# A change to a kernel

A Trainium2 kernel in raw Bass. Each change is traced through the code before it is run; then its result is given, and at the end why.

## The inputs

From the reference program:

~~~python
D_MODEL = 1024
BATCH = 1
SEQ = 512
DEPTH = 1
DEC_BATCH = 8
DEC_SEQ = 8
PAST_LEN = 2048
PAGE_SIZE = 128
POOL_WIDTH = D_MODEL // 4
POOL_WINDOWS = (2, 4, 8, 16)
POOL_GROUP = POOL_WIDTH // len(POOL_WINDOWS)
POOL_HIST = max(POOL_WINDOWS) - 1
HEAD_DIM = 64
NSA_WIDTH = D_MODEL - POOL_WIDTH
N_HEADS = NSA_WIDTH // HEAD_DIM
GQA_GROUP = 4
KV_HEADS = N_HEADS // GQA_GROUP
KV_WIDTH = KV_HEADS * HEAD_DIM
CMP_BLOCK = 32
CMP_STRIDE = 16
CMP_HID = 2 * HEAD_DIM
SEL_BLOCK = 64
N_SEL = 16
WINDOW = 512
N_BRANCH = 3
Q_BLOCK = 128
IN_WIDTH = 2 * POOL_WIDTH + 2 * NSA_WIDTH + N_BRANCH * 2 * KV_WIDTH + N_BRANCH * N_HEADS
EPS = 1e-6
NEG = -1e30
FORCE = 1e4
kernel_name = 'hymba_pool_nsa_decoder_step'
_drawn_inputs = setup_inputs
def setup_inputs(seed: int = 0) -> dict:
    key = jax.random.key(seed)
    ks = jax.random.split(key, 24)
    n_pages = PAST_LEN // PAGE_SIZE
    n_used = DEC_BATCH * n_pages
    n_phys = n_used + n_used // 4
    win_len = min(WINDOW, PAST_LEN)
    f32 = jnp.float32
    nrm = lambda k, shape, s=1.0: jax.random.normal(k, shape, f32) * s
    page_table = jax.random.permutation(ks[0], n_phys)[:n_used].reshape(DEC_BATCH, n_pages).astype(jnp.int32)
    return {
        'x_prompt': nrm(ks[1], (BATCH, SEQ, D_MODEL)),
        'x_sample': nrm(ks[2], (DEC_BATCH, DEC_SEQ, D_MODEL)),
        'c_prompt': nrm(ks[3], (BATCH, D_MODEL)),
        'c_sample': nrm(ks[4], (DEC_BATCH, D_MODEL)),
        'cache_cmp_kv': nrm(ks[5], (DEPTH, n_phys, PAGE_SIZE, 2, KV_HEADS, HEAD_DIM)),
        'cache_slc_kv': nrm(ks[6], (DEPTH, n_phys, PAGE_SIZE, 2, KV_HEADS, HEAD_DIM)),
        'state_win_kv': nrm(ks[7], (DEPTH, DEC_BATCH, win_len, 2, KV_HEADS, HEAD_DIM)),
        'state_pool': nrm(ks[8], (DEPTH, DEC_BATCH, POOL_HIST, POOL_WIDTH)),
        'page_table': page_table,
        'norm_w': 1.0 + nrm(ks[9], (DEPTH, D_MODEL), 0.05),
        'w_ada': nrm(ks[10], (DEPTH, D_MODEL, 3 * D_MODEL), 0.5 * D_MODEL ** -0.5),
        'b_ada': nrm(ks[11], (DEPTH, 3 * D_MODEL), 0.02),
        'w_in': nrm(ks[12], (DEPTH, D_MODEL, IN_WIDTH), D_MODEL ** -0.5),
        'pool_w': nrm(ks[13], (DEPTH, len(POOL_WINDOWS), POOL_GROUP, POOL_GROUP), POOL_GROUP ** -0.5),
        'pool_scale': 1.0 + nrm(ks[14], (DEPTH, POOL_WIDTH), 0.1),
        'phi_w1': nrm(ks[15], (DEPTH, CMP_BLOCK, 2, HEAD_DIM, CMP_HID), (CMP_BLOCK * HEAD_DIM) ** -0.5),
        'phi_pe': nrm(ks[16], (DEPTH, CMP_BLOCK, 2, HEAD_DIM), 0.1),
        'phi_w2': nrm(ks[17], (DEPTH, 2, CMP_HID, HEAD_DIM), 1.4 * CMP_HID ** -0.5),
        'gn_pool': 1.0 + nrm(ks[18], (DEPTH, POOL_WIDTH), 0.05),
        'gn_nsa': 1.0 + nrm(ks[19], (DEPTH, NSA_WIDTH), 0.05),
        'w_out': nrm(ks[20], (DEPTH, D_MODEL, D_MODEL), D_MODEL ** -0.5),
        'final_norm': 1.0 + nrm(ks[21], (D_MODEL,), 0.05),
    }
def setup_inputs(seed=0):
    import zlib
    import numpy as np
    out = dict(_drawn_inputs(seed))
    spreads = {}
    factors = {'cache_slc_kv': 2.861, 'pool_scale': 6.357, 'gn_pool': 8.0, 'gn_nsa': 6.854}
    for name, (base, spread) in spreads.items():
        noise = np.random.default_rng([zlib.crc32(name.encode()), seed]).standard_normal(out[name].shape)
        drawn = base * np.exp(spread * noise) if base else spread * noise
        out[name] = __import__('jax').numpy.asarray(drawn.astype(out[name].dtype))
    for name, factor in factors.items():
        out[name] = (out[name] * factor).astype(out[name].dtype)
    return out
~~~

## The kernel

This version passes the check below. Parts that the changes do not touch are left out, as marked.

~~~python
from contextlib import ExitStack
import concourse.bass as bass
from concourse import mybir
from concourse.alu_op_type import AluOpType as ALU
ACT = mybir.ActivationFunctionType
AX = mybir.AxisListType.X
F32 = mybir.dt.float32
BF16 = mybir.dt.bfloat16
I32 = mybir.dt.int32
P = 128
EPS = 1e-6
NEG = -1e30
# ... lines 13 to 15 left out
        self.eng, self.sem, self.n, self.at = eng, sem, 0, None
    def enter(self, turn, per_turn):
        self.before, self.at, self.per_turn, self.n = self.n, turn * per_turn, per_turn, 0
# ... lines 19 to 21 left out
    def done(self, ins, passed=None):
        ins.then_inc(self.sem, 1)
        self.n += 1
        if self.at is None:
            self.eng.wait_ge(self.sem, self.n)
        else:
            self.eng.wait_ge(self.sem, self.at + (self.before + self.n))
        if passed is not None:
            self.eng.sem_inc(passed, 1)
def program(nc, x_prompt, x_sample, c_prompt, c_sample, cache_cmp_kv, cache_slc_kv, state_win_kv, state_pool,
# ... lines 32 to 35 left out
    T, D = x_prompt.shape[1:]
    DB, TS = x_sample.shape[:2]
    NS = DB * TS
    n_phys, page, _, G, d = cache_cmp_kv.shape[1:]
    n_pages = page_table.shape[1]
    PAST = n_pages * page
    KV = 2 * G * d
# ... lines 43 to 46 left out
    HID = phi_w1.shape[4]
    SPAN = phi_w1.shape[1]
    ST = SPAN // 2
    KC = D // P
# ... lines 51 to 55 left out
    NSTR = PAST // ST
    NC = NSTR - 1
    PSTR = T // ST
    PC = PSTR - 1
    JP = ST // 2
    NB = DB + 1
    GR = G * R * TS
    SCALE = d ** -0.5
    NSEL = PAST // SB + 1
    KEEP = 16
    assert NSEL - 1 > KEEP and SB // ST * (NSEL - 1) == NSTR and TS <= SB
    POOL_WINDOWS = (2, 4, 8, 16)
    assert PW == 2 * P and HIST == POOL_WINDOWS[-1] - 1
# ... lines 69 to 74 stand in the diff
            return ctx.enter_context(nc.semaphore(name))
        def at(name, shape, offset, dtype=F32):
            return nc.alloc_sbuf_tensor_at(name, shape, dtype, offset=offset)
        top = -(-nc.sbuf_base // 64) * 64
        def region(nbytes):
            nonlocal top
            start = top
            top += -(-nbytes // 32) * 32
            assert top <= nc.sbuf_usable_end, top
# ... lines 84 to 103 left out
        NVEC = 3 * KC + KC + KC + 4 * SPAN // 4
        vec_t = own("vec_t", [P, NVEC])
        ada_t = own("ada_t", [P, 3 * KC, NB])
        ada_mul = own("ada_mul", [P, KC, NB])
# ... lines 108 to 111 left out
        stride_f = own("stride_f", [P, DB + 2])
# ... lines 113 to 122 left out
        CH = 4
        quad_i = own("quad_i", [P, ST // CH, DB], I32)
        R_HT = region(KC * (T + NS) * 4)
# ... lines 126 to 132 left out
        R_X = region(2 * ST * KV * 4)
        R_W = region(2 * KC * 512 * 4)
        hT = at("hT", [P, KC, T + NS], R_HT)
# ... lines 136 to 138 left out
        w1 = at("w1", [P, 2 * JP, 2, HID], R_W1)
        caches = [at(f"cache{u}", [P, ST, KV], R_X + u * ST * KV * 4) for u in range(2)]
# ... lines 141 to 150 left out
        cs_wide = at("cs_wide", [P, KC, SLOT], R_D + 15360 + 12 * D)
# ... lines 152 to 161 left out
        wcols = [at(f"wcols{u}", [P, KC, 512], R_W + u * KC * 512 * 4) for u in range(2)]
# ... lines 163 to 169 left out
        xp = at("xp", [PSTR, ST, KV], R_X)
        xpt = at("xpt", [P, JP, 2 * G, PSTR], R_X + ST * KV * 4)
        hid_p = at("hid_p", [P, 2, G, PC], R_X + ST * KV * 4 + JP * 2 * G * PSTR * 4)
# ... lines 173 to 197 left out
        assert w_at <= R_W + 2 * KC * 512 * 4
# ... lines 199 to 221 left out
        by = []
# ... lines 223 to 239 left out
        NCH = ST // 4 + 1
        kts = [at(f"kts{u}", [P, 2 * G, ST, SQ], (R_D, R_KT)[u]) for u in range(2)]
# ... lines 242 to 256 left out
        part = in_k("part", [GR, 2, 8])
# ... lines 258 to 264 left out
        x_at = R_X + ST * KV * 4 + JP * 2 * G * PSTR * 4 + 1024
        def in_x(name, shape):
# ... lines 267 to 272 left out
            assert x_at <= R_X + 2 * ST * KV * 4
# ... lines 274 to 291 left out
        zw = [at(f"zw{u}", [P, KC, ZW], R_W + (24576, 16384)[u]) for u in range(2)]
        w_o = [at("w_o0", [P, 6, D], R_X), at("w_o1", [P, 2, D], R_W + 24576)]
        mixT = [at(f"mixT{u}", [P, KC, P], R_D + u * 4 * D) for u in range(2)]
        mixed_rows = [at("mixed_rows0", [P, D], R_D + 8 * D), at("mixed_rows1", [P, D], R_KT)]
        y_rows = [at(f"y_rows{u}", [P, D], R_KT + (1 + u) * 4 * D) for u in range(2)]
        gate_bc = at("gate_bc", [NB, D], R_W + 8 * D)
        gate_all = at("gate_all", [P, 2, D], R_W + 16 * D)
        norm_row = at("norm_row", [P, D], R_W)
        x_again = [at(f"x_again{u}", [P, D], R_W1 + (1 + u) * 4 * D) for u in range(2)]
        osq = at("osq", [P, D], R_W + 4 * D)
        assert (DB - 2) % NBUF == 0 and 24 * D <= ST * KV * 4
        ostat = at("ostat", [P, NT + 1, 4], R_W + 12 * D)
# ... lines 304 to 311 stand in the diff
        k = Z_LEAD
        for b in range(DB):
            z_solid.append([k, k + 1] if k % (NT + 1) == NT and k + 1 < NZ else [k])
            k = z_solid[b][-1] + 1
            z_split.append([k] if k < NZ else [])
            k += 1
        assert z_solid[DB - 1] == [NZ - 1]
        MH = H // 2
        units = []
# ... lines 321 to 324 left out
                    for s in range(2):
                        units.append(("full", g, m, t, s))
        NU = len(units)
        full_upto = [sum(1 for x in units[:i + 1] if x[0] == "full") for i in range(NU)]
        cmp_upto = [i + 1 - full_upto[i] for i in range(NU)]
        ps = ctx.enter_context(nc.psum_tensor("ps", [P, 8, 512], F32))
        const_made = sem("const_made")
        pool_own = sem("pool_own")
        pages_made = sem("pages_made")
# ... lines 334 to 340 stand in the diff
        page_cast = sem("page_cast")
        turned_small = sem("turned_small")
        vec_made = sem("vec_made")
        pe_sum = sem("pe_sum")
        pe_rows_made = sem("pe_rows_made")
        pe_bias_made = sem("pe_bias_made")
        strides_made = sem("strides_made")
        cache_in = [sem(f"cache_in{u}") for u in range(2)]
        pairs_turned = [sem(f"pairs_turned{u}") for u in range(2)]
# ... lines 350 to 359 left out
        comp_k_out = sem("comp_k_out")
        comp_v_out = sem("comp_v_out")
# ... lines 362 to 442 left out
        ada_turned = sem("ada_turned")
# ... lines 444 to 462 left out
        def _(pool):
            own_step = Steps(pool, pool_own)
            def gather_cache(b):
                pool.indirect_dma_start(
                    out=caches[b % 2][:].rearrange("p j c -> p (j c)"), out_offset=None, in_=cmp_rows,
                    in_offset=bass.IndirectOffsetOnAxis(ap=stride_i[:, b:b + 1], axis=0),
                ).then_inc(cache_in[b % 2], 16)
# ... lines 470 to 478 left out
            pool.tensor_copy(stride_f[:, DB:DB + 1], stride_i[:, 0:1])
# ... lines 480 to 483 left out
            pool.memset(sel_sum[:], 0.0)
            pool.memset(sel_rep[:], 0.0)
            pool.memset(sel_t[:], 0.0)
            pool.memset(old_mask[:], 0.0)
            pool.memset(causal[:], 0.0)
            pool.memset(cmp_mask[:], 0.0)
            pool.memset(cmp_any[:], 1.0)
            pool.memset(pool_bd[:], 0.0)
            own_step.done(pool.memset(new_mask[:], 0.0))
# ... lines 493 to 500 stand in the diff
            select(sel_seq[:], sel_seq[:], [[-1, NS]], -1, TS, ALU.is_ge, 0.0)
            for r in range(R):
                sums_of = sel_sum[:, 0:G * TS].rearrange("p (g t) -> p g t", t=TS)
                select(sums_of, sums_of, [[-R * TS, G], [-1, TS]], -r * TS, 1, ALU.not_equal, 1.0)
            for k in range(4):
                select(sel_rep[:], sel_rep[:], [[-TS, G], [0, R], [-1, TS]], -k * SQ, 1, ALU.not_equal, 1.0)
            select(sel_t[:], sel_t[:], [[0, G * R], [-1, TS]], 0, 1, ALU.not_equal, 1.0)
            select(causal[:], causal[:], [[-1, P]], 0, 1, ALU.is_ge, NEG)
            select(cmp_mask[:], cmp_mask[:], [[P, NT], [-ST, PC]], -(SPAN - 1), 1, ALU.is_ge, NEG)
# ... lines 510 to 516 left out
            for b in range(2, DB):
                pool.wait_ge(pairs_turned[1], (b - 1) * JP)
                gather_cache(b)
                if b == 3:
                    pool.wait_ge(rstd_made, 1)
                    for t in range(NT + 1):
                        rows = P if t < NT else NS
                        pool.tensor_scalar(x_rows[0:rows, t, :], x_rows[0:rows, t, :], rstd[0:rows, t:t + 1], None, ALU.mult)
                    pool.drain().then_inc(xhat_made, 1)
            def gather_rows(n):
                b, c = divmod(n, ST // CH)
                pool.indirect_dma_start(
                    out=kv_rows[n % NROW][:].rearrange("p j c -> p (j c)"), out_offset=None, in_=slc_rows,
                    in_offset=bass.IndirectOffsetOnAxis(ap=quad_i[:, c, b:b + 1], axis=0),
# ... lines 531 to 537 left out
            for c in range(ST // CH):
                own_step.done(pool.tensor_scalar(quad_i[:, c, :], stride_f[:, 0:DB], float(ST // CH), float(c), ALU.mult, ALU.add))
# ... lines 540 to 542 left out
            own_step.done(pool.tensor_tensor(sums[0][:, :, PAD + 1:], uT[:, :, 1:], uT[:, :, 0:T - 1], ALU.add))
            own_step.done(pool.tensor_tensor(seq_sums[0][:, :, :, 1:], u_seq[:, :, :, 1:],
                                             u_seq[:, :, :, 0:HIST + TS - 1], ALU.add))
            def double(dst, src, parts, m, step):
                pool.tensor_tensor(sums[dst][parts, m, PAD:], sums[src][parts, m, PAD:],
                                   sums[src][parts, m, PAD - step:PAD + T - step], ALU.add)
                first = 2 * step - 1
                own_step.done(pool.tensor_tensor(seq_sums[dst][parts, m, :, first:], seq_sums[src][parts, m, :, first:],
                                                 seq_sums[src][parts, m, :, first - step:HIST + TS - step], ALU.add))
            low, high, whole = slice(0, d), slice(d, P), slice(0, P)
# ... lines 553 to 556 left out
            for n, w in enumerate(POOL_WINDOWS):
                m, parts = n // 2, (low, high)[n % 2]
                a, b = sums[n % 2][parts, m, PAD:], seq_sums[n % 2][parts, m, :, HIST:]
                pool.tensor_scalar(b, b, 1.0 / w, None, ALU.mult)
                own_step.done(pool.tensor_scalar(a, a, 1.0 / w, None, ALU.mult))
            for n in range(len(POOL_WINDOWS)):
                m, parts = n // 2, (low, high)[n % 2]
                a = sums[n % 2][parts, m, PAD:PAD + HIST + 1]
                own_step.done(pool.tensor_tensor(a, a, ramp[parts, m], ALU.mult))
# ... lines 566 to 578 left out
            for j in range(MH * NT):
# ... lines 580 to 584 left out
                own_step.done(pool.tensor_tensor(rows, rows, weighed[j % 2][:, 0].rearrange("p h c -> p (h c)"), ALU.add))
                own_step.done(pool.tensor_tensor(rows, rows, weighed[j % 2][:, 1].rearrange("p h c -> p (h c)"), ALU.add))
                pool.sem_inc(heads_added, 1)
            pool.memset(new_v[2][:], 0.0).then_inc(new_v_zero, 1)
            for n in range(8, DB * ST // CH):
                if n >= NROW:
                    b, c = divmod(n - NROW, ST // CH)
                    pool.wait_ge(pt_used, b * NCH + c + 1)
                gather_rows(n)
        N_STORED = 1 + 2 * (DB + 1) + 1 + 1 + DB + 1
        @block.sync
        def _(sp):
            def store_y(t):
                rows, y = ((P, y_prompt[0, t * P:(t + 1) * P]) if t < NT else
                           (NS, y_sample.rearrange("b t c -> (b t) c")))
                sp.wait_ge(y_made, t + 1)
                sp.dma_start(y, y_rows[t % 2][0:rows]).then_inc(y_stored[t % 2], 16)
            def vec_load(out, in_):
# ... lines 603 to 611 stand in the diff
            r = 0
            for src, n in ((b_ada, 3 * KC), (norm_w, KC), (gn_pool, PW // P), (gn_nsa, NW // P)):
                vec_load(vec[r:r + n, :], src.rearrange("l (n p) -> (l n) p", p=P))
                r += n
            pe_rows = phi_pe.rearrange("l (c j) k d -> k (l c) j d", j=2)
            for k in range(2):
                vec_load(vec[r + k * 2 * JP:r + (k + 1) * 2 * JP, :].rearrange("c (j d) -> c j d", j=2), pe_rows[k])
            sp.dma_start(x_rows[:, 0:NT, :], x_prompt[0].rearrange("(t p) c -> p t c", p=P)).then_inc(x_in, 16)
            sp.dma_start(x_rows[0:NS, NT, :], x_sample.rearrange("b t c -> (b t) c")).then_inc(x_in, 16)
# ... lines 621 to 627 left out
            for n in range(n_ada + len(IN_BLOCKS)):
# ... lines 629 to 642 left out
                if n - n_ada == 3:
                    sp.wait_ge(cmp_stored, 16)
                    sp.dma_start(xp[:].rearrange("p j c -> p (j c)"),
                                 new_cmp_p[0, 0].rearrange("(s j) k g d -> s (j k g d)", j=ST)).then_inc(xp_in, 16)
# ... lines 647 to 722 left out
        def _(pe):
# ... lines 724 to 726 left out
            def turn_vectors():
# ... lines 728 to 730 left out
                for c in range(KC):
# ... lines 732 to 734 left out
                pe0 = 5 * KC
                for c in range(2 * JP):
                    last = pe.matmul(ps[0:2, 3, 0:2 * HID], vec_t[:, pe0 + c:pe0 + 2 * JP + c + 1:2 * JP],
                                     w1[:, c].rearrange("p k h -> p (k h)"), start=(c == 0), stop=(c == 2 * JP - 1))
# ... lines 739 to 744 left out
                last.then_inc(pe_sum, 1)
            def ada_block(n):
                pe.wait_ge(wcols_in[n % 2], 16 * (n // 2 + 1))
                if n >= 2:
                    pe.wait_ge(comp_k_out, 2)
                    pe.wait_ge(comp_v_out, 2)
                    pe.wait_ge(ada_copied, n - 1)
                for c in range(KC):
                    q = c % 4
# ... lines 754 to 765 stand in the diff
                pe.wait_ge(comp_v_out, b + 1)
                if isinstance(b, int) and b == 0:
                    pe.wait_ge(ada_copied, 2)
                pe.matmul(ps[0:d, 6, 0:G * NC], w2[:, 0, :], hid[:, 0].rearrange("p g n -> p (g n)"),
                          start=True, stop=True)
                for g in range(G):
                    last = pe.matmul(ps[0:NC, 7, g * d:(g + 1) * d], hid[:, 1, g, :], w2[:, 1, :],
                                     start=True, stop=True)
                last.then_inc(comp_sum, 1)
            def turn_step(n):
# ... lines 776 to 781 stand in the diff
                    for c in range(KV // P):
                        last = pe.transpose(ps[:, (2 * n + j) % 3, c * P:(c + 1) * P],
                                            caches[b % 2][:, 2 * s + j, c * P:(c + 1) * P], ident[:])
                    last.then_inc(pairs_turned[j], 1)
# ... lines 786 to 791 stand in the diff
                odd, steps = xt[n % NXT][:, :, 1], xd[n % 2]
                for w, bank, x, width in ((w_both[:, s], 4, odd, NCE), (w1[:, s], 3, steps[:, 0], NCE),
                                          (w1[:, JP + s], 5, steps[:, 1], NCE - 1)):
                    if bank != 4:
                        pe.wait_ge(steps_made, 2 * n + (bank - 3) // 2 + 1)
                    if s == 0 and b >= 1:
                        if bank == 3:
                            pe.wait_ge(first_out, b)
                        else:
                            pe.wait_ge(both_out, 2 * b - (bank == 4))
                    for k in range(2):
                        out = ps[:, bank, k * G * NCE:(k + 1) * G * NCE].rearrange("p (g n) -> p g n", g=G)[:, :, 0:width]
                        last = pe.matmul(out, w[:, k, :], x[:, k * G:(k + 1) * G, 0:width], start=(s == 0 and k == 0),
                                         stop=(s == JP - 1), skip_group_check=True)
                    if bank == 5:
                        last.then_inc(pairs_used, 1)
                    elif s == JP - 1:
                        last.then_inc(sum_done, 1)
# ... lines 810 to 816 stand in the diff
                    add_step(n - 1)
            add_step(JP - 1)
            for e in range(2):
                pe.wait_ge(pairs_out[e], JP + 2)
            turn_vectors()
            pe.wait_ge(mix_in, 16 * 6)
            for m in range(PW // P):
                last = pe.transpose(ps[:, 1, m * DB * HIST:(m + 1) * DB * HIST], hist_rows[:, m * P:(m + 1) * P],
                                    ident[0:DB * HIST, 0:DB * HIST])
# ... lines 826 to 841 stand in the diff
                if s == 4:
                    if b == 3:
                        pe.wait_ge(ada_made, 1)
                    second_layer(b - 1)
            add_step(NSTEP - 1)
            for e in range(2):
                pe.wait_ge(pairs_out[e], NSTEP + 2)
            pe.wait_ge(xhat_made, 1)
            for n in range(2 * (NT + 1)):
# ... lines 851 to 867 left out
            def compressed_scores(turn):
# ... lines 869 to 871 left out
                for n in range(half_b):
                    for k in range(2):
                        bank = (turn + k) % 2
                        b = bank * half_b + n
                        for g in range(G):
                            blk, slot = ckeys[g]
                            parts = slice((blk + k) * SQ, (blk + k + 1) * SQ)
# ... lines 879 to 906 left out
            def compress_prompt():
# ... lines 908 to 918 left out
                for c in range(JP):
                    for e in range(2):
                        pe.wait_ge(xp_out[e], c + 1)
                    for k in range(2):
                        for m in range(2):
                            last = pe.matmul(ps[:, hid_p_bank[k], 0:G * PC].rearrange("p (g n) -> p g n", g=G),
                                             w1[:, m * JP + c, k, :], xpt[:, c, k * G:(k + 1) * G, m:m + PC],
# ... lines 926 to 930 left out
            pe.wait_ge(comp_k_out, 1 + DB)
            pe.wait_ge(comp_v_out, 1 + DB)
            for j, (n, turned, col, width, t, what, _) in enumerate(jobs):
# ... lines 934 to 948 left out
                for c in range(KC):
                    flags = dict(start=(c == 0), stop=(c == KC - 1))
# ... lines 951 to 986 left out
            def score(n):
# ... lines 988 to 991 left out
                if kind == "cmp":
                    for mm in range(R // 2):
                        for tt in range(NT):
                            for h in range(2):
                                at0 = (mm * NT + tt) * PCW
                                parts = slice(h * d, (h + 1) * d)
# ... lines 998 to 1000 left out
                else:
                    for h in range(2):
                        parts = slice(h * d, (h + 1) * d)
# ... lines 1004 to 1070 left out
            def open_banks(b):
                k, half = b % half_b, b // half_b
                for a in range(4):
                    pe.matmul(ps[0:GR, a, :], sel_rep[k * SQ:(k + 1) * SQ].rearrange("p g r t -> p (g r t)"),
                              chosen[k * SQ:(k + 1) * SQ, half, a * SQ:(a + 1) * SQ].unsqueeze(1).to_broadcast([SQ, ST, SQ]),
                              start=True, stop=False, skip_group_check=True)
            def gate_steps(k, c0, c1):
# ... lines 1078 to 1083 left out
                for c in range(c0, c1):
                    flags = dict(start=(c == 0), stop=(c == KC - 1))
# ... lines 1086 to 1092 left out
                if c1 == KC:
                    last.then_inc(z_done, 1)
            def tile_scores(b, a, db):
                parts = slice(a * SQ, (a + 1) * SQ)
# ... lines 1097 to 1101 left out
            def window_scores(b, a):
                parts = slice(a * SQ, (a + 1) * SQ)
# ... lines 1104 to 1111 left out
            def sample_scores(b):
# ... lines 1113 to 1127 left out
                new = slice(2 * d, 2 * d + 2 * TS)
                for db in range(2):
                    parts = slice(rb * SQ, (rb + 1) * SQ)
# ... lines 1131 to 1181 left out
            for k in range(Z_LEAD):
                gate_steps(k, 0, KC)
            for b in range(DB):
                sample_scores(b)
                for k in z_solid[b]:
                    gate_steps(k, 0, KC)
# ... lines 1188 to 1197 left out
                else:
                    pe.wait_ge(seq_exp, DB * EXPS)
                    for c in range(KC):
                        last = pe.transpose(ps[0:NB, 3 + c // 4, c % 4 * P:(c % 4 + 1) * P], ada_t[:, 2 * KC + c, :], ident[:])
# ... lines 1202 to 1204 left out
            for t in range(NT + 3):
# ... lines 1206 to 1223 left out
                if t >= 2:
# ... lines 1225 to 1231 left out
                    if n < NT:
                        for half in range(2):
                            for c in range(KC):
                                last = pe.matmul(ps[:, 3 + n % 2 * 2 + half, :], mixT[n % 2][:, c, :],
                                                 w_o[c // 6][:, c % 6, half * 512:(half + 1) * 512], start=(c == 0), stop=(c == KC - 1))
                    else:
                        for c in range(KC):
                            for half in range(2):
                                last = pe.matmul(ps[half * NS:(half + 1) * NS, 3 + n % 2 * 2, :], mixT[n % 2][:, c, 0:NS],
                                                 w_o[c // 6][:, c % 6, half * 512:(half + 1) * 512], start=(c == 0), stop=(c == KC - 1))
# ... lines 1242 to 1249 left out
        def copy_jobs(eng, e, steps):
            copy = eng.copy if e == 0 else eng.tensor_copy
            for j, (n, turned, col, width, t, what, c) in enumerate(jobs):
# ... lines 1253 to 1266 left out
                parts = [(slice(0, P), slice(0, P), 0, width)] if t is None or t < NT else \
                    [(slice(0, NS), slice(side * NS, (side + 1) * NS), side * (width // 2), width // 2) for side in range(2)]
# ... lines 1269 to 1277 left out
                elif turned:
                    m = (c - C_Q) // P
                    eng.tensor_scalar(qT[:, m, HALF:T], bank[:, 0:T - HALF], SCALE, None, ALU.mult)
                    for half in range(2):
                        for db in range(2):
                            rows = new[half * d + db * SQ:half * d + (db + 1) * SQ].rearrange("p (b t) -> p b t", t=TS)
                            h0 = (2 * m + half) * TS
                            for a in range(4):
                                last = eng.tensor_scalar(qs[a * SQ:(a + 1) * SQ, db, :, h0:h0 + TS], rows, SCALE, None, ALU.mult)
# ... lines 1287 to 1312 left out
        def _(act):
# ... lines 1314 to 1321 left out
            def copy_values(b):
                act.wait_ge(comp_sum, b + 1)
                act.copy(comp_v[0:NC, b, :], ps[0:NC, 7, 0:G * d]).then_inc(comp_v_out, 1)
            def copy_ada(n):
                act.wait_ge(ada_used, n + 1)
                act.copy(ada_rows[:, n * 512:(n + 1) * 512], ps[:, 6 + n % 2, :]).then_inc(ada_copied, 1)
# ... lines 1328 to 1335 left out
                act.copy(hid[:, :, :, 1:NC:2], third[:, :, :, 0:NCE - 1]).then_inc(both_out, 1)
            def gelu(b):
                if b == 0:
                    act.wait_ge(pe_bias_made, 1)
                act.wait_ge(sums_made, b + 1)
                for k in range(2):
                    rows = hid[:, k].rearrange("p g n -> p (g n)")
                    act.activation(rows, rows, ACT.Gelu_apprx_tanh, bias=pe_bias[:, k:k + 1]).then_inc(hidden, 1)
            for n in range(JP):
# ... lines 1345 to 1352 stand in the diff
                if s <= NT:
                    rows = P if s < NT else NS
                    own_step.done(act.activation(x_sq[0:rows], x_rows[0:rows, s, :], ACT.Square,
                                                 accum_out=sumsq[0:rows, s:s + 1]))
                    if s == NT:
                        act.drain().then_inc(sumsq_made, 1)
                elif s == JP - 1:
                    act.wait_ge(ms_made, 1)
                    act.sqrt(rstd[:], rstd[:]).then_inc(rstd_root, 1)
            for n in range(JP, NSTEP):
                b, s = divmod(n, JP)
                if n in ADA_AT:
                    copy_ada(ADA_AT[n])
# ... lines 1366 to 1453 left out
            for b in range(DB):
                def new_exp(n):
                    act.activation(pr_new[:, n * TS:(n + 1) * TS], ps[0:GR, 7, 2 * d + n * TS:2 * d + (n + 1) * TS], ACT.Exp,
                                   bias=shift[:, n:n + 1], accum_out=part[:, b % 2, 4 + 2 * n:5 + 2 * n]).then_inc(seq_exp, 1)
                def chunk_exp(c):
                    act.activation(pr[:, c, :].rearrange("p (j a i) -> p a j i", a=4, i=SQ),
                                   ps[0:GR, 0:4, c * P:(c + 1) * P].rearrange("p a (j i) -> p a j i", i=SQ), ACT.Exp,
                                   bias=shift[:, 0:1], accum_out=part[:, b % 2, c:c + 1]).then_inc(seq_exp, 1)
# ... lines 1462 to 1479 left out
                act.activation(pr[:, NCH - 1, :], ps[0:GR, NCH - 1, :], ACT.Exp, bias=shift[:, 1:2],
                               accum_out=part[:, b % 2, 5:6]).then_inc(seq_exp, 1)
# ... lines 1482 to 1485 left out
            def turned_scaled(n):
# ... lines 1487 to 1490 left out
                for c in range(4):
                    last = act.activation(mixT[n % 2][:, c, 0:rows], ps[:, 1, c * rows:(c + 1) * rows],
                                          ACT.Copy, scale=vec_t[:, 4 * KC + c:4 * KC + c + 1])
# ... lines 1494 to 1519 left out
        def _(dve):
            own_step = Steps(dve, dve_own)
            dve.sem_inc(pairs_out[1], 2)
            dve.sem_inc(comp_k_out, 1)
            dve.sem_inc(comp_v_out, 1)
# ... lines 1525 to 1532 left out
            own_step.done(dve.scalar_tensor_tensor(out=stride_f[:, DB + 1:DB + 2], in0=ps[:, 1, DB:DB + 1],
                                                   scalar=-float(PPS), in1=stride_f[:, DB:DB + 1],
                                                   op0=ALU.mult, op1=ALU.add))
            own_step.done(dve.tensor_scalar(stride_f[:, 0:DB], ps[:, 1, 0:DB], float(PPS), stride_f[:, DB + 1:DB + 2],
                                            ALU.mult, ALU.add))
            dve.tensor_copy(stride_i[:], stride_f[:, 0:DB]).then_inc(strides_made, 1)
            def copy_comp_keys(b):
# ... lines 1540 to 1542 left out
                dve.tensor_copy(comp_k[d:P, b, 0], keys[:, 1]).then_inc(comp_k_out, 1)
# ... lines 1544 to 1550 left out
            def copy_first(b):
                dve.wait_ge(sum_done, 2 * b + 2)
                if b >= 1:
                    dve.wait_ge(comp_sum, b)
                first = ps[:, 3, 0:2 * G * NCE].rearrange("p (k g n) -> p k g n", k=2, g=G)
                dve.tensor_copy(hid[:, :, :, 0:NC:2], first).then_inc(first_out, 1)
            def add_sums(b):
                dve.wait_ge(both_out, 2 * b + 2)
                dve.wait_ge(first_out, b + 1)
# ... lines 1560 to 1567 stand in the diff
            copy_first(0)
            add_sums(0)
            dve.wait_ge(turned_small, 2)
            dve.tensor_copy(vec_t[:], ps[:, 0, 0:NVEC]).then_inc(vec_made, 1)
            dve.wait_ge(turned_small, 3)
            dve.tensor_reduce(sel_ada[:], ident[:].rearrange("p (q b) -> p b q", b=SLOT)[:, 0:NB, :], AX, ALU.add)
            dve.tensor_copy(cs_wide[:, :, 0:NB], ps[:, 2, 0:KC * NB].rearrange("p (c b) -> p c b", b=NB)).then_inc(cs_made, 1)
            dve.wait_ge(pe_sum, 1)
            dve.tensor_copy(pe_rows_sum[:], ps[0:2, 3, 0:2 * HID]).then_inc(pe_rows_made, 1)
# ... lines 1577 to 1579 left out
            for n, w in enumerate(POOL_WINDOWS):
                a = ramp[n % 2 * d:(n % 2 + 1) * d, n // 2]
                own_step.done(dve.tensor_scalar(a, a, float(w), 1.0 / w, ALU.min, ALU.mult))
            dve.reciprocal(ramp[:], ramp[:]).then_inc(ramp_made, 1)
            dve.wait_ge(mix_in, 16 * 6)
            dve.tensor_tensor(pool_bd[:].rearrange("p a b -> p (a b)"), pool_bd[:].rearrange("p a b -> p (a b)"),
                              scale_row[:], ALU.mult).then_inc(mix_made, 1)
# ... lines 1587 to 1591 left out
            def norm_step(s):
                if s == JP - 2:
                    dve.wait_ge(sumsq_made, 2)
                    dve.tensor_scalar(rstd[:], sumsq[:], 1.0 / D, EPS, ALU.mult, ALU.add).then_inc(ms_made, 1)
            for n in range(JP, NSTEP):
                b, s = divmod(n, JP)
                copy_pairs(dve, dve.tensor_copy, 1, n)
                if s == 0 and b >= 2:
                    copy_first(b - 1)
                step_differences(n)
                if s == 1 and b >= 2:
                    add_sums(b - 1)
                if s == 4:
                    copy_comp_keys(b - 1)
                if b == 1:
                    norm_step(s)
# ... lines 1608 to 1614 stand in the diff
                                                    vec_t[:, 0:3 * KC].unsqueeze(2).to_broadcast([P, 3 * KC, NB]), ALU.add))
                    dve.scalar_tensor_tensor(out=ada_mul[:], in0=ada_t[:, KC:2 * KC, :], scalar=1.0,
                                             in1=vec_t[:, 3 * KC:4 * KC].unsqueeze(2).to_broadcast([P, KC, NB]),
                                             op0=ALU.add, op1=ALU.mult).then_inc(ada_made, 1)
            copy_first(DB - 1)
            add_sums(DB - 1)
            dve.wait_ge(ada_made, 1)
            for t in range(NT):
                dve.wait_ge(x_turned, 2 * t + 1)
                for c in range(4):
                    last = dve.tensor_scalar(hT[:, c, t * P:(t + 1) * P], ps[:, 1 + 2 * t % 4, c * P:(c + 1) * P],
                                             ada_mul[:, c, 0:1], ada_t[:, c, 0:1], ALU.mult, ALU.add)
# ... lines 1627 to 1629 left out
            for half in range(2):
# ... lines 1631 to 1635 left out
                own_step.done(dve.tensor_tensor(rows, bank, per_seq(ada_mul), ALU.mult))
                dve.tensor_tensor(rows, rows, per_seq(ada_t), ALU.add).then_inc(x_out[1], 1)
            own_step.done(dve.memset(groups[:], 0.0))
            cbanks = ps[0:GR, 6:8, :].rearrange("p a (b n) -> p (a b) n", n=P)[:, :, 0:NC]
            def compressed_peaks():
                dve.wait_ge(cscores, 2)
                own_step.done(dve.tensor_reduce(cpeak[:], cbanks, AX, ALU.max))
                for half in range(2):
                    some = slice(half * DB // 2, (half + 1) * DB // 2)
                    dve.tensor_tensor(cp[:, some, 0:NC], cbanks[:, some],
                                      cpeak[:, some].unsqueeze(2).to_broadcast([GR, DB // 2, NC]), ALU.subtract).then_inc(cshifted, 1)
            def compressed_probs():
                dve.wait_ge(cexp, 2)
                own_step.done(dve.tensor_reduce(csum[:], cp[:, :, 0:NC], AX, ALU.add))
                own_step.done(dve.reciprocal(csum[:], csum[:]))
                dve.tensor_tensor(cp[:, :, 0:NC], cp[:, :, 0:NC], csum[:].unsqueeze(2).to_broadcast([GR, DB, NC]), ALU.mult)\
# ... lines 1652 to 1656 left out
            def choose_blocks():
                per_block = SB // ST
                blocks = groups[:, :, 0:NSTR].rearrange("p a (s n) -> p a s n", n=per_block)
                dve.wait_ge(groups_out, 1)
                own_step.done(dve.tensor_reduce(imp[:, :, 0:NSEL - 1], blocks[:, :, :, 1:], AX, ALU.add))
                own_step.done(dve.scalar_tensor_tensor(out=imp[:, :, 0:NSEL - 1], in0=imp[:, :, 0:NSEL - 1], scalar=2.0,
                                                       in1=blocks[:, :, :, 0], op0=ALU.mult, op1=ALU.add))
                own_step.done(dve.tensor_tensor(
                    imp[:, :, 0:NSEL - 1], imp[:, :, 0:NSEL - 1],
                    groups[:, :, 1:1 + NSTR].rearrange("p a (s n) -> p a s n", n=per_block)[:, :, :, per_block - 1], ALU.add))
# ... lines 1667 to 1676 left out
                for half in range(2):
                    last = dve.tensor_scalar(chosen[:, half].rearrange("p (s n) -> p s n", n=per_block),
                                             imp[:, half, 0:NSEL - 1].unsqueeze(2).to_broadcast([P, NSEL - 1, per_block]),
                                             -1.0, NEG, ALU.is_gt, ALU.mult)
# ... lines 1681 to 1690 left out
            for h in range(R):
                parts = slice(h * PCW, h * PCW + PC)
# ... lines 1693 to 1701 left out
            own_step.done(dve.tensor_tensor(gates_c, gates_c, cmp_any[:].unsqueeze(2).to_broadcast([P, NT, H]), ALU.mult))
            for n in range(NU + 5):
                if n < NU:
                    kind, g, m, t, s = units[n]
                    b = n % 2 * 2
                    if kind == "cmp":
# ... lines 1708 to 1713 left out
                        for h in range(2):
                            by_head = every.rearrange("p (t h) n -> p h t n", h=R)
                            last = dve.tensor_tensor(
                                by_head[:, h:R:2, :, 0:PC],
                                ps[:, b + h, 0:R // 2 * NT * PCW].rearrange("p (m t n) -> p m t n", t=NT, n=PCW)[:, :, :, 0:PC],
                                cmp_mask[:].unsqueeze(1).to_broadcast([P, R // 2, NT, PC]), ALU.add)
# ... lines 1720 to 1727 left out
                if 2 <= n < NU + 2:
# ... lines 1729 to 1736 left out
                    if s == 1:
                        j = full_upto[n - 2] // 2 - 1
                        own_step.done(dve.reciprocal(share[j % 2][:], total[:, m, t]))
                        own_step.done(dve.tensor_tensor(
                            share[j % 2][:], share[j % 2][:],
                            gates[:, t, 6 * m:6 * m + 6].rearrange("p (h a) -> p a h", a=3)[:, 1:3, :], ALU.mult))
                if n >= 1 and n - 1 < NU and units[n - 1][0] == "cmp":
# ... lines 1744 to 1746 left out
                    own_step.done(dve.tensor_reduce(cshare[:], rows, AX, ALU.add))
                    own_step.done(dve.reciprocal(cshare[:], cshare[:]))
                    gate = gates[:, 0:NT, 3 * R * g:3 * R * (g + 1)].rearrange("p t (h a) -> p t h a", a=3)[:, :, :, 0]
                    own_step.done(dve.tensor_tensor(cshare[:].rearrange("p (t h) -> p t h", h=R),
                                                    cshare[:].rearrange("p (t h) -> p t h", h=R), gate, ALU.mult))
                    dve.tensor_tensor(rows, rows, cshare[:].unsqueeze(2).to_broadcast([P, NT * R, PC]), ALU.mult)\
                       .then_inc(cmp_made, 1)
                if n >= 4 and n - 4 < NU and units[n - 4][4] == 1:
# ... lines 1755 to 1758 left out
                    dve.tensor_tensor(weighed[j % 2][:].rearrange("p s h c -> p (s h) c"),
                                      ps[:, 7, 0:2 * P].rearrange("p (a c) -> p a c", c=d),
                                      share[j % 2][:].rearrange("p s h -> p (s h)").unsqueeze(2).to_broadcast([P, 4, d]),
                                      ALU.mult).then_inc(heads_weighed, 1)
# ... lines 1763 to 1782 left out
            own_step.done(dve.tensor_tensor(cmp_out[:], cmp_out[:], gate_rows[:, :, 0:1].to_broadcast([GR, DB, d]), ALU.mult))
            def finish_sample(b):
                u = b % NBUF
                dve.wait_ge(seq_exp, (b + 1) * EXPS)
                dve.tensor_reduce(coef[:, 0:1], part[:, b % 2, 0:5], AX, ALU.add)
                own_step.done(dve.tensor_tensor(coef[:, 1:2], part[:, b % 2, 5:6], part[:, b % 2, 6:7], ALU.add))
                own_step.done(dve.reciprocal(coef[:, 0:2], coef[:, 0:2]))
                own_step.done(dve.tensor_tensor(coef[:, 2:4], coef[:, 0:2], gate_rows[:, b, 1:3], ALU.mult))
                dve.wait_ge(pt_used, (b + 1) * NCH)
                dve.wait_ge(out_stored[u], b // NBUF * 16 + 16)
                own_step.done(dve.scalar_tensor_tensor(out=out_rows[u][:], in0=ps[0:GR, 7, 0:d], scalar=coef[:, 2:3],
                                                       in1=cmp_out[:, b, :], op0=ALU.mult, op1=ALU.add))
                dve.scalar_tensor_tensor(out=out_rows[u][:], in0=ps[0:GR, 7, d:2 * d], scalar=coef[:, 3:4],
                                         in1=out_rows[u][:], op0=ALU.mult, op1=ALU.add).then_inc(out_made, 1)
            def row_means(t):
                rows = P if t < NT else NS
                dve.wait_ge(osums, t + 1)
                for n, width in enumerate((PW, NW)):
                    last = dve.tensor_scalar(orstd[0:rows, t, n:n + 1], ostat[0:rows, t, n:n + 1], 1.0 / width, EPS,
                                             ALU.mult, ALU.add)
                last.then_inc(omeans, 1)
            for b in range(DB):
# ... lines 1805 to 1808 left out
                dve.tensor_scalar(shift[:, 0:1], top4[:, 0:1], top4[:, 1:2], -1.0, ALU.max, ALU.mult).then_inc(seq_peaks, 1)
                own_step.done(dve.tensor_reduce(top4[:, 3:4], ps[0:GR, NCH - 1, :], AX, ALU.max))
                dve.tensor_scalar(shift[:, 1:2], top4[:, 3:4], top4[:, 2:3], -1.0, ALU.max, ALU.mult).then_inc(seq_peaks, 1)
# ... lines 1812 to 1819 left out
            for t in range(NT + 4):
                if t <= NT:
# ... lines 1822 to 1829 left out
                    dve.scalar_tensor_tensor(out=m[0:rows, 0:PW], in0=ps[0:rows, 0, 0:PW], scalar=orstd[0:rows, t, 0:1],
                                             in1=z_gate[0:rows, t, 0:PW], op0=ALU.mult, op1=ALU.mult)
                    dve.scalar_tensor_tensor(out=m[0:rows, PW:], in0=nsa[0:rows, t, :] if t < NT else nsa_s[:], scalar=orstd[0:rows, t, 1:2],
                                             in1=z_gate[0:rows, t, PW:], op0=ALU.mult, op1=ALU.mult).then_inc(mixed_made, 1)
                if 1 <= t <= NT + 1:
# ... lines 1835 to 1839 left out
                    for c in range(4):
                        last = dve.tensor_scalar(mixT[n % 2][:, 4 + c, 0:rows], ps[:, 2, c * rows:(c + 1) * rows],
                                                 vec_t[:, 4 * KC + 4 + c:4 * KC + 5 + c], None, ALU.mult)
# ... lines 1843 to 1850 left out
                if t >= 3:
# ... lines 1852 to 1857 left out
                    if n < NT:
                        last = dve.tensor_tensor(y.rearrange("p (a n) -> p a n", a=2), ps[:, 3 + n % 2 * 2:5 + n % 2 * 2, :],
                                                 gate_all[:, 0, :].rearrange("p (a n) -> p a n", a=2), ALU.mult)
                    else:
                        for half in range(2):
                            own = slice(half * NS, (half + 1) * NS)
                            last = dve.tensor_tensor(y[:, half * 512:(half + 1) * 512], ps[own, 3 + n % 2 * 2, :],
                                                     gate_all[own, 1, 0:512], ALU.mult)
                    own_step.done(last)
                    dve.wait_ge(x_again_in[n % 2], 16 * (n // 2 + 1))
                    dve.tensor_tensor(y, y, x_again[n % 2][0:rows], ALU.add).then_inc(y_sum, 1)
                    dve.wait_ge(ysq, n + 1)
                    dve.tensor_scalar(orstd[0:rows, n, 2:3], ostat[0:rows, n, 2:3], 1.0 / D, EPS,
                                      ALU.mult, ALU.add).then_inc(ymeans, 1)
                    dve.wait_ge(yroots, n + 1)
                    own_step.done(dve.reciprocal(orstd[0:rows, n, 2:3], orstd[0:rows, n, 2:3]))
                    dve.scalar_tensor_tensor(out=y, in0=y, scalar=orstd[0:rows, n, 2:3], in1=norm_row[0:rows],
                                             op0=ALU.mult, op1=ALU.mult).then_inc(y_made, 1)
_INS = ["x_prompt", "x_sample", "c_prompt", "c_sample", "cache_cmp_kv", "cache_slc_kv", "state_win_kv", "state_pool",
        "page_table", "norm_w", "w_ada", "b_ada", "w_in", "pool_w", "pool_scale", "phi_w1", "phi_pe", "phi_w2",
        "gn_pool", "gn_nsa", "w_out", "final_norm"]
def _outs(i):
    depth, batch, seq = i["w_in"].shape[0], i["x_prompt"].shape[0], i["x_prompt"].shape[1]
    rows = i["cache_cmp_kv"].shape[3:]
# ... lines 1882 to 1902 left out
~~~

## The check

Each version is built for the chip and then run in the instruction-level simulator with its race detector on. The run must end, and the outputs must be finite and agree with the reference within bounds. A version can fail by a data race, a semaphore race, a deadlock, NaN or inf, wrong values, a read of memory that it has not written, or a refusal by the build. The simulator fills memory that was never written with NaN and refuses most reads of bytes that still belong to an earlier tile.

## Change 1, to the kernel above

~~~diff
--- before.py
+++ after.py
@@ -69,6 +69,7 @@
     assert NSTR == P and d == 64 and G == 3 and HID == P and GR == 96 and T <= WIN and KC == 8 and TS == 8 and DB == 8
     PPS = page // ST
     cmp_rows = cache_cmp_kv.rearrange("l n (s j) k g d -> (l n s) (j k g d)", j=ST)
+    half_rows = cache_cmp_kv.rearrange("l n (s j) k g d -> (l n s) (j k g d)", j=ST // 2)
     slc_rows = cache_slc_kv.rearrange("l n (s j) k g d -> (l n s) (j k g d)", j=4)
     with ExitStack() as ctx:
         def sem(name):
@@ -304,8 +305,8 @@
         orstd = at("orstd", [P, NT + 1, 4], R_W + 12 * D + 128)
         assert ST == 16 and WJ == 4
         EXPS = 7
-        ADA_AT = {JP + 5: 2, JP + 6: 3, JP + 7: 4, 2 * JP: 5}
-        ADA_TURN = 2 * JP + 2
+        ADA_AT = {JP + 2: 0, JP + 3: 1, JP + 7: 2, 2 * JP: 3, 2 * JP + 2: 4, 2 * JP + 3: 5}
+        ADA_TURN = 2 * JP + 5
         NZ = len(Z_BLOCKS) * (NT + 1)
         Z_LEAD = 2
         z_solid, z_split = [], []
@@ -334,7 +335,8 @@
         ident_made = sem("ident_made")
         page_in = sem("page_in")
         vec_in = sem("vec_in")
-        phi_in = sem("phi_in")
+        phi_in = [sem(f"phi_in{u}") for u in range(2)]
+        half_in = sem("half_in")
         dve_own = sem("dve_own")
         act_own = sem("act_own")
         silu_c = sem("silu_c")
@@ -493,8 +495,16 @@
             select(ident[:], ident[:], [[-1, P]], 0, 1, ALU.not_equal, 1.0)
             pool.drain().then_inc(ident_made, 1)
             pool.wait_ge(strides_made, 1)
-            gather_cache(0)
+            halves = quad_i[:, 0, 0:2]
+            for half in range(2):
+                own_step.done(pool.tensor_scalar(halves[:, half:half + 1], stride_f[:, 0:1], 2.0, float(half), ALU.mult, ALU.add))
+            for half in range(2):
+                pool.indirect_dma_start(
+                    out=caches[0][:, half * ST // 2:(half + 1) * ST // 2].rearrange("p j c -> p (j c)"), out_offset=None,
+                    in_=half_rows, in_offset=bass.IndirectOffsetOnAxis(ap=halves[:, half:half + 1], axis=0),
+                ).then_inc((cache_in[0], half_in)[half], 16)
             pool.wait_ge(cache_in[0], 16)
+            pool.wait_ge(half_in, 16)
             gather_cache(1)
             select(sel_prompt[:], sel_prompt[:], [[0, P]], 0, 1, ALU.not_equal, 1.0)
             select(sel_seq[:], sel_seq[:], [[1, NS]], TS, -TS, ALU.is_ge, 0.0)
@@ -603,9 +613,12 @@
                 sp.dma_start(out, in_).then_inc(vec_in, 16)
             sp.dma_start(page_i[:, 0:DB], page_table.rearrange("b i -> i b"), allow_slow_non_contiguous=True).then_inc(page_in, 16)
             w1_rows = phi_w1.rearrange("l (c j) k d h -> j k d (l c) h", j=2)
-            for j in range(2):
-                for k in range(2):
-                    sp.dma_start(w1[j * d:(j + 1) * d, :, k, :], w1_rows[j, k]).then_inc(phi_in, 16)
+            for part in range(2):
+                for m in range(2):
+                    some = slice(m * JP + part * JP // 2, m * JP + (part + 1) * JP // 2)
+                    for j in range(2):
+                        for k in range(2):
+                            sp.dma_start(w1[j * d:(j + 1) * d, some, k, :], w1_rows[j, k][:, some]).then_inc(phi_in[part], 16)
             vec_load(w2[:], phi_w2.rearrange("l k h d -> h (l k) d"))
             vec_load(c_rows[0:1, :], c_prompt)
             vec_load(c_rows[1:NB, :], c_sample)
@@ -754,12 +767,15 @@
                     last = pe.matmul(ps[q * SLOT:(q + 1) * SLOT, 6 + n % 2, :], cs_wide[:, c, :], wcols[n % 2][:, c, :],
                                      start=(c < 4), stop=(c >= KC - 4))
                 last.then_inc(ada_used, 1)
-            def turn_ada():
+            def turn_ada(part):
                 pe.wait_ge(ada_copied, n_ada)
-                for c in range(3 * KC):
+                pe.wait_ge(comp_k_out, 3)
+                pe.wait_ge(comp_v_out, 3)
+                for c in range(part * KC, (part + 1) * KC):
                     m = G * d + c * NB
                     last = pe.matmul(ps[:, 7, m:m + NB], ada_rows[:, c * P:(c + 1) * P], sel_ada[:], start=True, stop=True)
-                last.then_inc(ada_turned, 1)
+                if part == 2:
+                    last.then_inc(ada_turned, 1)
             def second_layer(b):
                 pe.wait_ge(hidden, b * 2 + 3)
                 pe.wait_ge(comp_k_out, b + 1)
@@ -776,6 +792,8 @@
                 b, s = divmod(n, JP)
                 if s == 0:
                     pe.wait_ge(cache_in[b % 2], b // 2 * 16 + 16)
+                if n == JP // 2:
+                    pe.wait_ge(half_in, 16)
                 for j in range(2):
                     if 2 * n + j >= 3:
                         pe.wait_ge(pairs_out[1 - j], n + j + 1)
@@ -786,6 +804,7 @@
             def add_step(n):
                 b, s = divmod(n, JP)
                 if b == 0:
+                    pe.wait_ge(phi_in[s // (JP // 2)], 16 * 8)
                     pe.wait_ge(w_both_made, s + 1)
                 for j in range(2):
                     pe.wait_ge(pairs_out[j], n + 3)
@@ -810,7 +829,6 @@
             n_ada = 3 * D // 512
             assert n_ada == 6
             pe.wait_ge(ident_made, 1)
-            pe.wait_ge(phi_in, 16 * 4)
             for n in range(JP):
                 turn_step(n)
                 if n:
@@ -826,16 +844,14 @@
             last.then_inc(turned_small, 1)
             turn_pe_bias()
             pe.wait_ge(cs_made, 1)
-            for n in range(2):
-                ada_block(n)
             pe.wait_ge(pe_bias_made, 1)
             pe.wait_ge(hist_out, 1)
             for n in range(JP, NSTEP):
                 b, s = divmod(n, JP)
                 if n in ADA_AT:
                     ada_block(ADA_AT[n])
-                if n == ADA_TURN:
-                    turn_ada()
+                if ADA_TURN <= n < ADA_TURN + 3:
+                    turn_ada(n - ADA_TURN)
                 turn_step(n)
                 if n > JP:
                     add_step(n - 1)
@@ -1345,8 +1361,6 @@
                 copy_pairs(act, act.copy, 0, n)
                 silu_step(n)
             copy_sums(0)
-            for n in range(2):
-                copy_ada(n)
             act.wait_ge(sumsq_made, 1)
             act.wait_ge(x_in, 32)
             def norm_step(s):
@@ -1560,8 +1574,8 @@
                 dve.tensor_tensor(hid[:, :, :, 0:NC:2], hid[:, :, :, 0:NC:2], both_sums[:], ALU.add)
                 dve.tensor_tensor(hid[:, :, :, 1:NC:2], both_sums[:, :, :, 0:NCE - 1], hid[:, :, :, 1:NC:2], ALU.subtract)\
                    .then_inc(sums_made, 1)
-            dve.wait_ge(phi_in, 16 * 4)
             for n in range(JP):
+                dve.wait_ge(phi_in[n // (JP // 2)], 16 * 8)
                 dve.tensor_tensor(w_both[:, n], w1[:, n], w1[:, JP + n], ALU.add).then_inc(w_both_made, 1)
                 copy_pairs(dve, dve.tensor_copy, 1, n)
                 step_differences(n)
@@ -1608,7 +1622,7 @@
                 if n == 2 * JP:
                     dve.wait_ge(rstd_root, 1)
                     dve.reciprocal(rstd[:], rstd[:]).then_inc(rstd_made, 1)
-                if n == 2 * JP + 5:
+                if n == ADA_TURN + 3:
                     dve.wait_ge(ada_turned, 1)
                     dve.wait_ge(comp_v_out, 3)
                     own_step.done(dve.tensor_tensor(ada_t[:], ps[:, 7, G * d:G * d + 3 * KC * NB].rearrange("p (c b) -> p c b", b=NB),
~~~

### Trace

1. Hunks in order.
 - `half_rows`: a view of the compressed cache with 8 tokens per row.
 - `ADA_AT` becomes {10:0, 11:1, 15:2, 16:3, 18:4, 19:5} with JP=8, and `ADA_TURN` moves from 18 to 21.
 - `phi_in` becomes a list of two, and `half_in` is new.
 - Pool: the first gather becomes two gathers into halves of `caches[0]`, with indices in `quad_i[:, 0, 0:2]`.
 - SP: `w1` is loaded by 16 DMAs in two parts.
 - PE: `turn_ada(part)` works in thirds in bank 7. New waits appear in `turn_step` and `add_step`. Blocks 0 and 1 move into the loop.
 - ACT: two early `copy_ada` calls go.
 - DVE: the phi wait moves into the loop, and the `ada_t` read moves from n=21 to n=24.

2. Gather indices. `stride_f` column 0 is a page number times PPS=8 plus the stride within the page. `half_rows` has 128/8=16 rows per page, so row 2*stride+half is right: stride 8p+s gives 16p+2s+half. The destination slices are `half * ST // 2` = 0 and 8, ending at 8 and 16, so each is 8 tokens of KV, the same width as a row.

3. Who writes the index bytes? Pool waits `strides_made` 1. DVE issues that on the `stride_i` copy, after an `own_step` on `stride_f[:, 0:DB]`. Both `tensor_scalar`s are wrapped in `own_step.done`, so Pool waits for completion before either gather is issued. The operands are SBUF fp32 in and int32 out with two immediates, values far below 2^24 and exact. GpSimd touches no PSUM here.

4. Are those indices overwritten during a gather? `quad_i[:, c, :]` is rewritten only after the b loop. Pool has by then passed `pool.wait_ge(cache_in[0], 16)` and `pool.wait_ge(half_in, 16)`. The two gathers use separate semaphores, so neither count can be met by the other DMA. That follows the Trainium skill's DMA page, which warns against in-flight transfers sharing one count.

5. Reads of `caches[0]`. `turn_step(n)` reads token slots 2s and 2s+1. Trips 0..3 read 0..7, covered by `cache_in[0]` ≥ 16 at s=0. Trip 4 reads 8 and 9, and `if n == JP // 2: pe.wait_ge(half_in, 16)` stands before it. Trips 5..7 follow on the same queue. For b=2, `cache_in[0]` reaches 32 and the wait is 2//2*16+16=32, so the old counting stands.

6. The phi split. For part 0 the slices are 0:4 and 8:12, for part 1 they are 4:8 and 12:16. Each part has 2*2*2=8 DMAs, hence 128, which is `16 * 8`. DVE at n reads `w1[:, n]` and `w1[:, JP + n]`, both in part n//4. PE at b=0, step s, waits the same part. `turn_vectors` reads every `w1` column, but it comes after `add_step(JP - 1)`, which has waited part 1. The removed `pe.wait_ge(phi_in, 16 * 4)` guarded nothing that `turn_step(0)` reads, since that uses `ident` and `caches`.

7. Ada blocks on PE against ACT. At n=10 PE runs `ada_block(0)` before `turn_step(10)`, and ACT runs `copy_ada(0)` at the top of its trip 10, so ACT waits on a PE point that needs only earlier ACT trips. Block 1 at n=11 is alike. At n=12, `second_layer(0)` waits `ada_copied` 2, met by ACT trips 10 and 11, so banks 6 and 7 are free.

8. Block 2 at n=15, bank 6: it waits `comp_k_out` 2 and `comp_v_out` 2 (initial 1 plus batch 0) and `ada_copied` 1. DVE copies the keys at n=12. The ACT call of `copy_values` is left out. The old schedule needed it before trip 13's `copy_ada(2)`, so it must come earlier than trip 15. Block 3 at n=16 goes to bank 7. Block 4 at n=18 needs `ada_copied` 3, so block 2 has left bank 6. Block 5 at n=19 needs 4, so block 3 has left bank 7.

9. Suspicion: `second_layer(1)` at n=20 overwrites banks 6 and 7, and it waits `ada_copied` only `if isinstance(b, int) and b == 0`. Formerly `turn_ada` at n=18 waited all six copies; now it comes later. Can PE write while ACT is still in `copy_ada(4)` or `copy_ada(5)`? Before that call PE ran `add_step(19)`, which waits `pairs_out[0]` ≥ 22. From a start of 2 (the ACT increment is left out; DVE shows `pairs_out[1], 2`), that is ACT's `copy_pairs` of trip 19. The printed head of ACT's loop body runs `if n in ADA_AT: copy_ada(ADA_AT[n])` first, so both copies precede it. The Trainium skill's PSUM page calls the ScalarE queue strict FIFO. The pair is ordered, though by an indirect chain.

10. Thirds of `turn_ada`. At n=21 it waits `ada_copied` 6 (ACT trip 19) and both comp counts 3, meaning batch 1's keys and values are out of banks 6 and 7. DVE copies those keys at trip 20, and `copy_values(1)` waits only `comp_sum` 2, which PE gave at n=20. No cycle shows. The columns are 192+9c, c=0..23, ending at 408 of 512. Each is a single matmul with `start=True`. Clearing the written bits leaves data alone, so earlier thirds survive. Banks 0..5 serve the steps between, and no other bank 7 write falls between n=21 and n=23.

11. Reader: DVE at n = 24 waits `ada_turned` 1, which only part 2 increments, at PE n=23. Matmuls finish in order, so all 24 are in. Before it, `copy_first(2)` waits `sum_done` 6 from `add_step(23)`, run at PE n=24 without needing DVE's ada work. The next bank 7 writer is `second_layer(2)` at n=28, b=3, which waits `ada_made` 1. `copy_values(1)` is behind DVE's own `comp_v_out` 3 wait.

12. Longer lives. `cs_wide` is now read up to n=19 and `ada_rows` up to n=23. The aliases of those regions are left out. Pool's rewrite of the later row buffers stands after its b loop, which needs `pairs_turned[1]` 48, well past trip 24. The two waits removed from ACT ordered its norm work behind PE's early phase. ACT's `copy_pairs(8)` needs a PE transpose after that phase, but its place relative to `norm_step` is left out. SP's `wcols` loop has left-out lines too. It can only run later, and nothing printed on PE before n=20 waits on SP past those loads and the early ones.

13. Two semaphores are added. No fault was met. The riskiest access is `second_layer(1)` over banks 6 and 7, closed by `pe.wait_ge(pairs_out[j], n + 3)` in `add_step(19)`. What remains uncertain is unseen aliasing. A pass is expected.

Verdict before the run: it passes the check (chance of passing: 85 in 100).

### Result

The version passed the check. It also gave the right result on a Trainium2 chip.

## Why change 1 passed

A near version failed with a semaphore race:

~~~text
SemaphoreRace: DVE (I-6998) waits for semaphore $106 phi_in >= 128, which can be met by SP (I-684) (incremented it to 16), SP (I-685) (incremented it to 32), SP (I-686) (incremented it to 48), SP (I-687) (incremented it to 64), SP (I-688) (incremented it to 80), SP (I-689) (incremented it to 96), SP (I-690) (incremented it to 112), SP (I-691) (incremented it to 128) and also by SP (I-688) (incremented it to 80), SP (I-689) (incremented it to 96), SP (I-690) (incremented it to 112), SP (I-691) (incremented it to 128), SP (I-692) (incremented it to 144), SP (I-693) (incremented it to 160), SP (I-694) (incremented it to 176), SP (I-695) (incremented it to 192): on hardware the wait may pass aft [cut]
~~~

From that version to this one (the hunks that bear on the fault; 2 others are left out):

~~~diff
--- before.py
+++ after.py
@@ -336,5 +336,6 @@
         page_in = sem("page_in")
         vec_in = sem("vec_in")
-        phi_in = sem("phi_in")
+        phi_in = [sem(f"phi_in{u}") for u in range(2)]
+        half_in = sem("half_in")
         dve_own = sem("dve_own")
         act_own = sem("act_own")
@@ -617,5 +619,5 @@
                     for j in range(2):
                         for k in range(2):
-                            sp.dma_start(w1[j * d:(j + 1) * d, some, k, :], w1_rows[j, k][:, some]).then_inc(phi_in, 16)
+                            sp.dma_start(w1[j * d:(j + 1) * d, some, k, :], w1_rows[j, k][:, some]).then_inc(phi_in[part], 16)
             vec_load(w2[:], phi_w2.rearrange("l k h d -> h (l k) d"))
             vec_load(c_rows[0:1, :], c_prompt)
@@ -803,5 +805,5 @@
                 b, s = divmod(n, JP)
                 if b == 0:
-                    pe.wait_ge(phi_in, 16 * (8 if s < JP // 2 else 16))
+                    pe.wait_ge(phi_in[s // (JP // 2)], 16 * 8)
                     pe.wait_ge(w_both_made, s + 1)
                 for j in range(2):
@@ -1574,5 +1576,5 @@
                    .then_inc(sums_made, 1)
             for n in range(JP):
-                dve.wait_ge(phi_in, 16 * (8 if n < JP // 2 else 16))
+                dve.wait_ge(phi_in[n // (JP // 2)], 16 * 8)
                 dve.tensor_tensor(w_both[:, n], w1[:, n], w1[:, JP + n], ALU.add).then_inc(w_both_made, 1)
                 copy_pairs(dve, dve.tensor_copy, 1, n)
~~~

The easiest place to break is the split `w1` load. SP issues 16 DMAs, 8 per part, and `dve.tensor_tensor(w_both[:, n], w1[:, n], w1[:, JP + n], ALU.add)` starts once part 0 is counted in.

The near version put all 16 on one `phi_in`, and DVE waited for 128 on trips 0 to 3. Its message says that 128 can be met by I-684 to I-691, or also by increments from I-688 to I-695. I-692 to I-695 are the ninth to twelfth loads, likely part 1. The add could then read a `w1` slice still in flight. The rule is in the message, and the Trainium skill's DMA page says the same: transfers in flight that share a semaphore can fill each other's count.

Here `.then_inc(phi_in[part], 16)` gives each part its own semaphore. Only 8 DMAs raise each, so `16 * 8` is the full total and means all 8 have landed. `dve.wait_ge(phi_in[n // (JP // 2)], 16 * 8)` and PE's matching wait choose the right part.

The near version had no `half_in`. Its gather and `turn_step` lines are not printed and the cut message does not name the gathers, so whether the two gathers into `caches[0]` shared a count there is not shown. Here `half_in` gives the second gather its own count.

The trace in hindsight. The forecast was right. Step 4 states the deciding rule, but for the gathers. Step 6 recounts 2*2*2 = 8 DMAs and 128 correctly, yet does not say why the parts need separate semaphores or that 128 is each one's whole total.

Step 8 (`copy_values`), step 9 (ACT's increment of `pairs_out[0]`) and step 12 (region aliases, the place of `norm_step`, SP's `wcols` loop) rested on left-out lines. The simulator pass settles that its race detector found no race there in this version. The chip's right result is reported separately and does not prove every ordering.

To carry over. When one load is split into parts so that consumers can start early, check that no wait for one part counts on a semaphore that another part, which may still be in flight, also raises, unless the wait asks for the full total of all parts, or that other increment is ordered after the wait or after the increments that the wait counts.
